# Feed-forward activation conversion: engine choice and tick schedule of the quadrant-combination step

A Trainium2 kernel in Tile, reviewed for correctness before it was run.

## The reference

~~~python
import math
import jax, jax.numpy as jnp
from jax import lax
import numpy as np
D_MODEL = 2048
BATCH = 1
SEQ = 256
DEPTH = 2
N_A_LAYERS = DEPTH // 2
N_B_LAYERS = DEPTH - N_A_LAYERS
MEM_LEN = 256
MEM_HEADS = 4
MEM_HEAD_DIM = 128
MEM_WIDTH = MEM_HEADS * MEM_HEAD_DIM
MIX_WIDTH = D_MODEL
POOL_WIDTH = MIX_WIDTH - MEM_WIDTH
POOL_WINDOWS = (2, 4, 8, 16)
N_POOL_GROUPS = len(POOL_WINDOWS)
POOL_GROUP = POOL_WIDTH // N_POOL_GROUPS
DIFF_HEAD_DIM = 64
DIFF_V_DIM = 2 * DIFF_HEAD_DIM
DIFF_HEADS = POOL_WIDTH // DIFF_V_DIM
DIFF_QK_WIDTH = DIFF_HEADS * DIFF_HEAD_DIM
DIFF_V_WIDTH = DIFF_HEADS * DIFF_V_DIM
KV_WIDTH = 2 * DIFF_QK_WIDTH + DIFF_V_WIDTH
ROPE_THETA = 500000.0
ROPE_DIM = DIFF_HEAD_DIM // 4
D_FF = 4 * D_MODEL
Q_BLOCK = 128
EPS = 1e-6
NEG_INF = -1e30
kernel_name = 'yoco_pool_diffattn_memory_hybrid'
def rms_norm(x, g):
    xf = x.astype(jnp.float32)
    y = xf * lax.rsqrt(jnp.mean(xf * xf, axis=-1, keepdims=True) + EPS)
    return (y * g.astype(jnp.float32)).astype(x.dtype)
def rope_tables(seq):
    pos = jnp.arange(seq, dtype=jnp.float32)
    inv = ROPE_THETA ** (-(jnp.arange(ROPE_DIM // 2, dtype=jnp.float32) * 2.0) / ROPE_DIM)
    ang = pos[:, None] * inv[None, :]
    return jnp.cos(ang), jnp.sin(ang)
def partial_rope(t, cos, sin):
    half = ROPE_DIM // 2
    c = cos[None, :, None, :].astype(t.dtype)
    s = sin[None, :, None, :].astype(t.dtype)
    r1, r2, rest = t[..., :half], t[..., half:ROPE_DIM], t[..., ROPE_DIM:]
    return jnp.concatenate([r1 * c - r2 * s, r1 * s + r2 * c, rest], axis=-1)
def causal_multiscale_pool(u):
    B, S, _ = u.shape
    groups = u.astype(jnp.float32).reshape(B, S, N_POOL_GROUPS, POOL_GROUP)
    csum = jnp.cumsum(groups, axis=1)
    t = jnp.arange(S)
    outs = []
    for g, w in enumerate(POOL_WINDOWS):
        cg = csum[:, :, g]
        lag = jnp.pad(cg, ((0, 0), (w, 0), (0, 0)))[:, :S]
        count = jnp.minimum(t + 1, w).astype(jnp.float32)[None, :, None]
        outs.append((cg - lag) / count)
    mean = jnp.stack(outs, axis=2)
    return (mean - groups).astype(u.dtype)
def memory_cross_attention(q, mem, mem_norm_g, w_mem_kv, mq_g, mk_g):
    B, S, _ = q.shape
    M = mem.shape[1]
    mkv = rms_norm(mem, mem_norm_g) @ w_mem_kv
    k = mkv[..., :MEM_WIDTH].reshape(B, M, MEM_HEADS, MEM_HEAD_DIM)
    v = mkv[..., MEM_WIDTH:].reshape(B, M, MEM_HEADS, MEM_HEAD_DIM)
    q = rms_norm(q.reshape(B, S, MEM_HEADS, MEM_HEAD_DIM), mq_g)
    k = rms_norm(k, mk_g)
    s = jnp.einsum('bqhd,bkhd->bhqk', q, k).astype(jnp.float32) * (MEM_HEAD_DIM ** -0.5)
    p = jax.nn.softmax(s, axis=-1).astype(v.dtype)
    o = jnp.einsum('bhqk,bkhd->bqhd', p, v)
    return o.reshape(B, S, MEM_WIDTH)
def differential_attention(q1, q2, k1, k2, v, lam):
    B, S, H, dk = q1.shape
    dv = v.shape[-1]
    nb = S // Q_BLOCK
    scale = dk ** -0.5
    key_pos = jnp.arange(S)
    def blockify(t):
        return t.reshape(B, nb, Q_BLOCK, H, dk).transpose(1, 0, 2, 3, 4)
    def one_block(args):
        q1b, q2b, start = args
        q_pos = start + jnp.arange(Q_BLOCK)
        mask = key_pos[None, :] <= q_pos[:, None]
        def probs(qb, k):
            s = jnp.einsum('bqhd,bkhd->bhqk', qb, k).astype(jnp.float32) * scale
            return jax.nn.softmax(jnp.where(mask, s, NEG_INF), axis=-1)
        a = probs(q1b, k1) - lam * probs(q2b, k2)
        return jnp.einsum('bhqk,bkhd->bqhd', a.astype(v.dtype), v)
    starts = jnp.arange(nb) * Q_BLOCK
    out = lax.map(one_block, (blockify(q1), blockify(q2), starts))
    return out.transpose(1, 0, 2, 3, 4).reshape(B, S, H, dv)
def shared_kv(x, kv_norm, w_kv, k_norm, cos, sin):
    B, S, _ = x.shape
    kv = rms_norm(x, kv_norm) @ w_kv
    k1 = kv[..., :DIFF_QK_WIDTH].reshape(B, S, DIFF_HEADS, DIFF_HEAD_DIM)
    k2 = kv[..., DIFF_QK_WIDTH:2 * DIFF_QK_WIDTH].reshape(B, S, DIFF_HEADS, DIFF_HEAD_DIM)
    v = kv[..., 2 * DIFF_QK_WIDTH:].reshape(B, S, DIFF_HEADS, DIFF_V_DIM)
    k1 = partial_rope(rms_norm(k1, k_norm), cos, sin)
    k2 = partial_rope(rms_norm(k2, k_norm), cos, sin)
    return k1, k2, v
def squared_relu_mlp(h, w1, w2):
    z = jax.nn.relu(h @ w1)
    return (z * z) @ w2
def setup_inputs(seed: int = 0) -> dict:
    key = jax.random.key(seed)
    ks = jax.random.split(key, 20)
    f32 = jnp.float32
    def nrm(k, shape, scale):
        return jax.random.normal(k, shape, f32) * scale
    def gain(k, shape, noise=0.02):
        return 1.0 + noise * jax.random.normal(k, shape, f32)
    return {
        'x': nrm(ks[0], (BATCH, SEQ, D_MODEL), 1.0),
        'mem': nrm(ks[1], (BATCH, MEM_LEN, D_MODEL), 1.0),
        'mix_norm': gain(ks[2], (DEPTH, D_MODEL)),
        'w_in': nrm(ks[3], (DEPTH, D_MODEL, MIX_WIDTH), D_MODEL ** -0.5),
        'w_out': nrm(ks[4], (DEPTH, MIX_WIDTH, D_MODEL), 0.5 * MIX_WIDTH ** -0.5),
        'mem_norm': gain(ks[5], (DEPTH, D_MODEL)),
        'w_mem_kv': nrm(ks[6], (DEPTH, D_MODEL, 2 * MEM_WIDTH), D_MODEL ** -0.5),
        'mem_q_norm': gain(ks[7], (DEPTH, MEM_HEAD_DIM)),
        'mem_k_norm': gain(ks[8], (DEPTH, MEM_HEAD_DIM)),
        'ffn_norm': gain(ks[9], (DEPTH, D_MODEL)),
        'w_ff1': nrm(ks[10], (DEPTH, D_MODEL, D_FF), D_MODEL ** -0.5),
        'w_ff2': nrm(ks[11], (DEPTH, D_FF, D_MODEL), 0.5 * D_FF ** -0.5),
        'pool_w': nrm(ks[12], (N_A_LAYERS, N_POOL_GROUPS, POOL_GROUP, POOL_GROUP), POOL_GROUP ** -0.5),
        'pool_scale': gain(ks[13], (N_A_LAYERS, POOL_WIDTH), 0.1),
        'kv_norm': gain(ks[14], (D_MODEL,)),
        'w_kv': nrm(ks[15], (D_MODEL, KV_WIDTH), D_MODEL ** -0.5),
        'k_norm': gain(ks[16], (DIFF_HEAD_DIM,)),
        'q_norm': gain(ks[17], (N_B_LAYERS, DIFF_HEAD_DIM)),
        'diff_lambda': nrm(ks[18], (N_B_LAYERS, 4, DIFF_HEAD_DIM), 0.1),
        'subln_norm': gain(ks[19], (N_B_LAYERS, DIFF_V_DIM)),
    }
def reference(x, mem, mix_norm, w_in, w_out, mem_norm, w_mem_kv, mem_q_norm, mem_k_norm,
              ffn_norm, w_ff1, w_ff2, pool_w, pool_scale, kv_norm, w_kv, k_norm, q_norm,
              diff_lambda, subln_norm):
    B, S, _ = x.shape
    cos, sin = rope_tables(S)
    sk1 = sk2 = sv = None
    for i in range(DEPTH):
        if i == N_A_LAYERS:
            sk1, sk2, sv = shared_kv(x, kv_norm, w_kv, k_norm, cos, sin)
        u = rms_norm(x, mix_norm[i]) @ w_in[i]
        if i < N_A_LAYERS:
            a = i
            pooled = causal_multiscale_pool(u[..., :POOL_WIDTH])
            token_out = jnp.einsum('bsgc,gcd->bsgd', pooled, pool_w[a]).reshape(B, S, POOL_WIDTH) * pool_scale[a]
            mem_q = u[..., POOL_WIDTH:]
        else:
            b = i - N_A_LAYERS
            lam_init = 0.8 - 0.6 * math.exp(-0.3 * i)
            q1 = u[..., :DIFF_QK_WIDTH].reshape(B, S, DIFF_HEADS, DIFF_HEAD_DIM)
            q2 = u[..., DIFF_QK_WIDTH:2 * DIFF_QK_WIDTH].reshape(B, S, DIFF_HEADS, DIFF_HEAD_DIM)
            q1 = partial_rope(rms_norm(q1, q_norm[b]), cos, sin)
            q2 = partial_rope(rms_norm(q2, q_norm[b]), cos, sin)
            lq = diff_lambda[b].astype(jnp.float32)
            lam = jnp.exp(jnp.sum(lq[0] * lq[1])) - jnp.exp(jnp.sum(lq[2] * lq[3])) + lam_init
            o = differential_attention(q1, q2, sk1, sk2, sv, lam)
            token_out = (rms_norm(o, subln_norm[b]) * (1.0 - lam_init)).reshape(B, S, DIFF_V_WIDTH)
            mem_q = u[..., 2 * DIFF_QK_WIDTH:]
        mem_out = memory_cross_attention(mem_q, mem, mem_norm[i], w_mem_kv[i], mem_q_norm[i], mem_k_norm[i])
        x = x + jnp.concatenate([token_out, mem_out], axis=-1) @ w_out[i]
        x = x + squared_relu_mlp(rms_norm(x, ffn_norm[i]), w_ff1[i], w_ff2[i])
    return x
_drawn_inputs = setup_inputs
def setup_inputs(seed=0):
    import zlib
    import numpy as np
    out = dict(_drawn_inputs(seed))
    spreads = {}
    factors = {'mix_norm': 6.318,
     'mem_norm': 8.0,
     'mem_q_norm': 8.0,
     'mem_k_norm': 8.0,
     'ffn_norm': 3.539,
     'kv_norm': 8.0,
     'k_norm': 8.0,
     'q_norm': 8.0,
     'subln_norm': 8.0}
    for name, (base, spread) in spreads.items():
        noise = np.random.default_rng([zlib.crc32(name.encode()), seed]).standard_normal(out[name].shape)
        drawn = base * np.exp(spread * noise) if base else spread * noise
        out[name] = __import__('jax').numpy.asarray(drawn.astype(out[name].dtype))
    for name, factor in factors.items():
        out[name] = (out[name] * factor).astype(out[name].dtype)
    return out
~~~

## The kernel before

This version passed the check below.

Parts that the change does not touch are left out, as marked.

~~~python
import math
from contextlib import ExitStack
import numpy as np
import concourse.bass as bass
import concourse.tile as tile
from concourse import mybir
from concourse._compat import with_exitstack
F32 = mybir.dt.float32
F32R = mybir.dt.float32r
BF16 = mybir.dt.bfloat16
AF = mybir.ActivationFunctionType
ALU = mybir.AluOpType
AX = mybir.AxisListType
PSUM = bass.MemoryType.PSUM
P = 128
T = 256
NK = 16
HEADS = 12
EPS = 1e-6
LAM_INIT = 0.8 - 0.6 * math.exp(-0.3)
NH = 725
NBLK = 5800
SLOTS, AHEAD, LOADS, KOFF, RAWS = 6, 3, 3, 2, 4
LAG = 4
CN = 0.5 ** (1.0 / 3.0)
LNC = math.log(CN)
G_MIX, G_MEM, G_FFN, G_KV = 0, 32, 64, 96
G_PS, G_MQ, G_MK, G_QN, G_KN, G_SUB = 112, 124, 126, 128, 129, 130
G_QR, G_KR = 131, 163
NPAR = 195
C_ID, C_MASK, C_COS, C_SIN, C_INV = 0, 128, 256, 288, 320
NCST = 336
NLAM = 256
WIN = (2, 4, 8, 16)
# ... lines 35 to 80 left out
class Feed:
    def __init__(self, tc, wst, wpool, rows, plan, dry):
# ... lines 83 to 93 left out
        if not dry:
            self.hi = wpool.tile([P, SLOTS * 512], F32R, name="hi_ring")
            self.lo = wpool.tile([P, SLOTS * 512], F32R, name="lo_ring")
            self.busy = [False] * (SLOTS + 4)
            self.at = 0
    def load(self, upto):
        while self.lp < min(upto, len(self.plan.loads)):
# ... lines 101 to 103 left out
            if r[0] == "N":
                n = min(1024, (self.plan.npos - 8 * r[1]) * P)
                t = self.wpool.tile([P, 1024], F32, tag="raw", bufs=RAWS, name=f"raw{h}")
            else:
                self.turn += 1
                c = self.turn % (3 + len(self.more))
                if c > 2:
                    pool, tag = self.more[c - 3]
                    self.lent[r] = tag
                    t = pool.tile([P, 1024], F32, tag=tag, name=f"slab{h}")
                else:
                    t = self.rows.tile([P, 1024], F32, tag="rows", bufs=3, name=f"slab{h}")
# ... lines 116 to 120 left out
            if r[0] == "S" and r[2] == 0:
                self.nc.gpsimd.dma_start(
                    t[:, 512:1024], self.wst[other, :, 512:1024], accum_op=ALU.add
                )
# ... lines 125 to 140 left out
    def _split(self, job, src, n):
        a = self._slots(n)
        if a is None:
            return False
        if a < SLOTS:
            hi, lo = self.hi[:, a * 512 : (a + n) * 512], self.lo[:, a * 512 : (a + n) * 512]
        else:
            which, c = divmod((a - SLOTS) * 512, 1024)
            hi, lo = (self.extra[which][:, b + c : b + c + n * 512] for b in (0, 1024))
        cast = self.nc.scalar.copy(hi, src)
        if self.pp < 2 or job[0] == "S" and job[2] == 0:
            self.tc.keep_in_program_order(cast)
        self.nc.vector.tensor_sub(lo, src, hi.bitcast(F32))
        self.split[job] = (hi, lo, range(a, a + n))
        return True
    def _prepare(self, p):
        sub, add = self.nc.vector.tensor_sub, self.nc.vector.tensor_add
        self.load(self.plan.need[p] + 1 + LOADS)
        if p[0] == "R":
            if not self._split(p, self.raw[("N", p[1])], 2):
                return False
            del self.raw[("N", p[1])]
            return True
        if p[0] == "N":
            r = ("N", p[1] // 2)
            c = p[1] % 2 * 512
            if not self._split(p, self.raw[r][:, c : c + 512], 1):
                return False
            if c:
                del self.raw[r]
            return True
        ra, rb = self.raw[("S", p[1], 0)], self.raw[("S", p[1], 1)]
        t = ra[:, 0:512]
        if p[0] == "K":
            return True
        src, n = ((ra, 2), (t, 1), (rb, 2), (rb, 2))[p[2]]
        if not self._split(p, src, n):
            return False
        if p[2] == 0:
            sub(t, t, ra[:, 512:1024])
        if p[2] == 2:
            two = rb.rearrange("p (a c) -> p a c", a=2)
            add(two, t.unsqueeze(1).to_broadcast([P, 2, 512]), two)
        if p[2] == 3:
            for r in (("S", p[1], 0), ("S", p[1], 1)):
                del self.raw[r]
                self.lent.pop(r, None)
        return True
    def fill(self, job):
        i = self.plan.where[job]
        while self.pp < min(i + 1 + self.ahead, len(self.plan.prep)):
            if not self._prepare(self.plan.prep[self.pp]):
                assert self.pp > i
                break
            self.pp += 1
    def free(self, job):
        for i in self.split.pop(job)[2]:
            self.busy[i] = False
    def skip(self, what):
        if self.dry:
            self.plan.entries.append(what)
        self.pos += what[4]
    def quad(self, what):
        job = ("N", self.pos // 4)
        if self.dry:
            self.plan.entries.append(what)
            if self.pos % 4 == 0:
                self.plan.jobs.append(job)
                if self.rows_whole:
                    self.plan.whole.add(self.pos // 8)
            return Nothing(), Nothing()
        if self.pos // 8 in self.plan.whole:
            job = ("R", self.pos // 8)
            if self.pos % 8 == 0:
                self.fill(job)
            c = self.pos // 4 % 2 * 512
            return tuple(x[:, c : c + 512] for x in self.split[job][:2])
        if self.pos % 4 == 0:
            self.fill(job)
        return self.split[job][:2]
    def block(self, what):
        hi, lo = self.quad(what)
        s = slice(self.pos % 4 * P, self.pos % 4 * P + P)
        return hi[:, s], lo[:, s]
    def used(self, n=1):
        self.pos += n
        if self.dry:
            self.plan.npos = self.pos
        elif (self.pos - 1) // 8 in self.plan.whole:
            if self.pos % 8 == 0:
                self.free(("R", self.pos // 8 - 1))
        elif self.pos % 4 == 0:
            self.free(("N", self.pos // 4 - 1))
    def slab(self, rows):
        if self.dry:
            self.plan.slabs.append(rows)
        self.slab_no += 1
        return self.slab_no - 1
    def job(self, n, j):
        job = ("S", n, j)
        if self.dry:
            self.plan.jobs.append(job)
            return Nothing(), Nothing()
        self.fill(job)
        return self.split[job][:2]
    def job_used(self, n, j):
        if not self.dry:
            self.free(("S", n, j))
STEPS = (1, 2, 3, 4, 6, 7, 8, 10)
NB = 26
PHASES = (
    ("A", 0, 2), ("B", 0, 6), ("A", 2, 11), ("B", 6, 16), ("A", 11, 21), ("B", 16, 26), ("A", 21, 32)
)
GENTLE = (1, 2, 5, 6)
LAST = len(PHASES) - 1
def ffn_plan(tiles):
    ready = {}
    for t, what in enumerate(tiles):
        if what[0] == "f" and what[1] % 2:
            ready[what[1] // 2] = t + LAG
    jobs = [(p, i, j) for p, (_, a, b) in enumerate(PHASES) for i in range(a, b) for j in range(4)]
    items = []
    turns = {}
    phase = since = 0
    for t, what in enumerate(tiles):
        room = 2 if phase == 0 or phase in GENTLE and since < 2 else 4
        since += 1
        first = len(items)
        while jobs and room and ready[jobs[0][1]] <= t and jobs[0][0] == phase:
            items.append(("s", *jobs.pop(0)))
            room -= 1
            if not jobs or jobs[0][0] != phase:
                items.append(("end", phase))
                if PHASES[phase][2] == NB:
                    turns = {61 + h: h for h in range(4)}
                phase += 1
                since = 0
                break
        if t in turns:
            assert len(items) - first > 2
            items.insert(first + 1, ("turn", turns[t]))
        items.append(what)
    assert not jobs
    return items
class Halves:
    def __init__(self, parts, n=NK // 2):
        self.parts = parts
        self.n = n
    def __getitem__(self, key):
        p, k, *rest = key
        n = self.n
        if isinstance(k, slice):
            h = k.start // n
            k = slice(k.start - n * h, k.stop - n * h)
        else:
            h, k = divmod(k, n)
        return self.parts[h][(p, k, *rest)]
@with_exitstack
def trunk(ctx: ExitStack, tc: tile.TileContext, *args):
    plan = Plan()
    none = Nothing()
    program(none, none, plan, True, *[none] * len(args))
    plan.close()
    program(ctx, tc, plan, False, *args)
    return plan.order
def program(ctx, tc, plan, dry, xT, memT, par, lam, cst, wst, yT):
    nc = tc.nc
    cp = ctx.enter_context(tc.tile_pool(name="cp", bufs=1))
    sp = ctx.enter_context(tc.tile_pool(name="sp", bufs=1))
    wp = ctx.enter_context(tc.tile_pool(name="wp", bufs=1))
    tp = ctx.enter_context(tc.tile_pool(name="tp", bufs=1))
    vp = ctx.enter_context(tc.tile_pool(name="vp", bufs=1))
    pp = ctx.enter_context(tc.tile_pool(name="pp", bufs=1, space=PSUM))
    dp = ctx.enter_context(tc.tile_pool(name="dp", bufs=1, space=bass.MemoryType.DRAM))
    nc.scalar.preload_act_table_set("natural_log_exp_and_others")
    feed = Feed(tc, wst, wp, tp, plan, dry)
    acc = {}
    pend = {}
    now = [0]
    def at(d, fn, rank=0):
        pend.setdefault(now[0] + d, []).append((rank, fn))
    def tick():
        now[0] += 1
        for _, fn in sorted(pend.pop(now[0], []), key=lambda r: r[0]):
            fn()
    def flush():
        while pend:
            tick()
    def vt(name):
        return vp.tile([P, T], F32, tag="v", bufs=6, name=name)
    def bk(tag, name, shape=(P, 512)):
        return pp.tile(list(shape), F32, tag=tag, bufs=1, name=name)
    turnm = [0]
    def mmt(name):
        turnm[0] += 1
        return bk(f"m{(turnm[0] - 1) % 3}", name)
    def stt(out, a, s, b, op0, op1, **kw):
        nc.vector.scalar_tensor_tensor(out=out, in0=a, scalar=s, in1=b, op0=op0, op1=op1, **kw)
    param = cp.tile([P, NPAR], F32, name="param")
    const = cp.tile([P, NCST - P], F32, name="const")
    def in_halves(name):
        return Halves(
            [sp.tile([P, NK // 2, 512], F32R, tag=f"S2{i}", name=f"{name}{i}") for i in "ab"]
        )
    memraw = sp.tile([P, NK, T], F32, tag="S1", name="memraw")
    def resid_part(i, name):
        if i == "a":
            both = sp.tile([P, 8, T], F32, tag="resida", name=name)
            return [both[:, 0:4, :], both[:, 4:8, :]]
        return [sp.tile([P, 4, T], F32, tag=f"resid{i}", name=name)]
    resid = Halves([x for i in "acd" for x in resid_part(i, f"resid{i}")], 4)
    gmem = cp.tile([P, NK], F32, name="gmem")
    nc.scalar.dma_start(gmem, par[:, G_MEM : G_MEM + NK])
# ... lines 354 to 372 left out
    ones_d = cp.tile([P, P], F32, name="ones_d")
    ones_h = cp.tile([P, 2], F32, name="ones_h")
    eps = cp.tile([P, 1], F32, name="eps")
    lnc = cp.tile([P, 1], F32, name="lnc")
    nc.vector.memset(ones_d, 1.0 / 2048)
    ones_r = cp.tile([P, P], F32R, name="ones_r")
    nc.vector.tensor_copy(ones_r, ones_d)
    nc.vector.memset(eps, EPS)
    nc.vector.memset(lnc, LNC)
    nc.gpsimd.memset(ones_h, 1.0 / 128)
    warm = pp.tile([P, P], F32, tag="st", bufs=1, name="warm")
    for _ in range(9):
# ... lines 385 to 397 left out
    def rough(lns, n):
        w = [cp.tile([P, 16], F32, tag="w8", bufs=8, name="rc")[:, :n] for _ in range(2)]
# ... lines 400 to 403 left out
    def rsqrt_cols(out, v, h=None):
        n = v.shape[-1]
        if h is None:
            h = rough([(slice(0, n), v, {})], n)
        w = [cp.tile([P, 16], F32, tag="w8", bufs=8, name="rc")[:, :n] for _ in range(2)]
# ... lines 409 to 411 left out
    def stat(name):
        return pp.tile([P, T], F32, tag="st", bufs=1, name=name)
# ... lines 414 to 446 left out
    def wide_step(ps, what, xs, k, i=None, w_first=False):
        i = k if i is None else i
        hi, lo = feed.quad(what)
        xh, xl = ([xs[:, k, o + t * P : o + t * P + P] for t in range(2)] for o in (0, T))
# ... lines 451 to 477 left out
    def rstd_from(name):
        st = stat("st_" + name)
        parts = tp.tile([P, 2, T], F32R, tag="rowsq", bufs=1, name="parts")
# ... lines 481 to 483 left out
        r = vp.tile([P, T], F32, tag="r_" + name, name="r_" + name)
        rsqrt(r, st)
        return r
    def columns(name):
# ... lines 488 to 493 left out
        v = cp.tile([P, 2], F32, tag="m2", bufs=12, name="cv")
        nc.vector.tensor_scalar_add(v, st[:, 0:4].rearrange("p (a b) -> p a b", b=2)[:, :, 0], EPS)
        col = cp.tile([P, 2], F32, tag="c_" + name, name="c_" + name)
        rsqrt_cols(col, v)
        col2 = cp.tile([P, 2], F32, tag="d_" + name, name="d_" + name)
        nc.vector.tensor_mul(col2, col, col)
        return col, col2
    def key_rows(ps, cols, d):
        n = 512 // d
        raw = tp.tile([P, 2, 512], F32, tag="rows", bufs=3, name="krow")
        v = vp.tile([P, 2, n], F32, tag="w16", bufs=6, name="kv")
        for t in range(2):
            nc.scalar.activation(raw[:, t, :], ps[t], AF.Copy, scale=cols[0][:, t : t + 1])
            sq = tp.tile([P, 512], F32, tag="rowsq", bufs=1, name="ksq")
# ... lines 508 to 513 left out
        y = vp.tile([P, 2 * n], F32, tag="w16", bufs=6, name="ky")
        rsqrt_cols(y, v)
        for t in range(2):
            rows = raw[:, t, :].rearrange("p (h d) -> p h d", d=d)
            yb = y[:, t * n : t * n + n].unsqueeze(2).to_broadcast([P, n, d])
            nc.vector.tensor_mul(rows, rows, yb)
        return raw
    def query_rows(ps, cols, d):
        raw = tp.tile([P, 2, 512], F32, tag="rows", bufs=3, name="qrow")
        n = 512 // d
        v = vp.tile([P, 2 * n], F32, tag="w16", bufs=6, name="qv")
        for t in range(2):
            nc.scalar.copy(raw[:, t, :], ps[t])
            sq = tp.tile([P, 512], F32, tag="rowsq", bufs=1, name="qsq")
# ... lines 528 to 537 left out
    def query_scale(v, cols):
        n = v.shape[-1] // 2
        y = vp.tile([P, 2 * n], F32, tag="y16", bufs=3, name="qy")
# ... lines 541 to 546 left out
    def rope(raw, tabs):
        rows = raw.rearrange("p t (h d) -> p t h d", d=64)
        c, s = (x.rearrange("p (t d) -> p t d", t=2).unsqueeze(2) for x in tabs)
        a = cp.tile([P, 2, 8, 16], F32, tag="rope_a", bufs=1, name="ra")
        b = vp.tile([P, 2, 8, 16], F32, tag="rope_b", bufs=1, name="rb")
        nc.vector.tensor_mul(a, rows[:, :, :, 0:16], c.to_broadcast([P, 2, 8, 16]))
        nc.vector.tensor_mul(
            b[:, :, :, 0:8], rows[:, :, :, 8:16], s[:, :, :, 0:8].to_broadcast([P, 2, 8, 8])
        )
        nc.vector.tensor_mul(
            b[:, :, :, 8:16], rows[:, :, :, 0:8], s[:, :, :, 8:16].to_broadcast([P, 2, 8, 8])
        )
        nc.vector.tensor_add(rows[:, :, :, 0:16], a, b)
    def rope_tables(g, name):
        tabs = []
        for i, c in enumerate((C_COS, C_SIN)):
            t = cp.tile([P, 32], F32, name=f"{name}{i}")
            gb = param[:, g + 16 * i : g + 16 * i + 16].unsqueeze(1).to_broadcast([P, 2, 16])
            nc.vector.tensor_mul(
                t.rearrange("p (a b) -> p a b", a=2),
# ... lines 567 to 587 left out
    def mem_query(src, gq, cols):
        q = [vp.tile([P, T], F32R, tag="v", bufs=6, name=f"mq{i}") for i in range(2)]
# ... lines 590 to 593 left out
        y = cp.tile([P, 2], F32, tag="m2", bufs=12, name="mq_y")
# ... lines 595 to 603 left out
        def root(st):
            v2 = cp.tile([P, 2], F32, tag="m2", bufs=12, name="mq_v")
# ... lines 606 to 614 left out
    def mem_head(q, y, k, v, e, pT, out, lag, tag, o_tag):
        def scores():
# ... lines 617 to 623 left out
            m = cp.tile([P, 2], F32, tag="m2", bufs=12, name="mm_max")
            nc.vector.tensor_reduce(out=m, in_=s, axis=AX.X, op=ALU.max, negate=True)
            nc.vector.tensor_mul(m, m, y)
            z = cp.tile([P, 2], F32, tag="m2", bufs=12, name="mm_sum")
# ... lines 628 to 632 left out
            def norm():
                zr = cp.tile([P, 2], F32, tag="m2", bufs=12, name="mm_rec")
# ... lines 635 to 656 left out
                    nc.tensor.matmul(
                        o, v(mb)[a], pT[:, b, mb, :],
                        start=mb + a + b == 0, stop=mb == 1 and a == 1,
                    )
            nc.scalar.copy(out[:, 0:T], o)
            nc.vector.tensor_sub(out[:, T : 2 * T], o, out[:, 0:T].bitcast(F32))
        at(lag, scores, 3)
        at(lag + 4, turn, 2)
        at(lag + 8, pv, 1)
    def mem_gain(l):
        g = cp.tile([P, 1], F32, tag=f"mqg{l}", name=f"mqg{l}")
        nc.vector.tensor_scalar_mul(g, gcol(G_MQ + l), 128.0 ** -0.5)
        return g
    def add_square(key, src, first, act=False):
        if first:
            acc[key] = vp.tile([P, T], F32, tag="acc", bufs=1, name="acc")
            nc.gpsimd.tensor_mul(acc[key], src, src)
            return
        sq = vt("psq")
        if act:
            nc.scalar.activation(sq, src, AF.Square)
        else:
            nc.gpsimd.tensor_mul(sq, src, src)
        nc.gpsimd.tensor_add(acc[key], acc[key], sq)
    def later_square(n):
        if n == 0:
            acc["x"] = vp.tile([P, T], F32, tag="acc", bufs=1, name="acc")
            nc.scalar.activation(acc["x"], resid[:, 0, :], AF.Square)
            return
        sq = vt("later")
        nc.scalar.activation(sq, resid[:, n, :], AF.Square)
        nc.vector.tensor_add(acc["x"], acc["x"], sq)
    def resid_add(ps, n):
        nc.vector.tensor_add(resid[:, n, :], resid[:, n, :], ps[:, 0:T])
        nc.vector.tensor_add(resid[:, n, :], resid[:, n, :], ps[:, T : 2 * T])
    def resid_done(n, splits, square=True):
        for dst, g in splits:
            split_gain(dst[:, n, :], resid[:, n, :], gcol(g + n))
        if square:
            add_square("x", resid[:, n, :], n == 0)
    def ffn(l, xs, tag, done):
        if l:
            za = in_halves("za1")
        else:
            za = sp.tile([P, NK, 512], F32R, tag="S1", name="za0")
        zb = sp.tile([P, NK, 512], F32R, tag=tag, name=f"zb{l}")
        room = sp.tile([P, 4096], F32, tag="big", name=f"room{l}")
        feed.rows_whole = True
        pairs = [room[:, 1024 * j : 1024 * j + 1024] for j in range(3)]
        douts = [room[:, 3072 + 512 * j : 3584 + 512 * j] for j in range(2)]
        r2, r2c = [], []
        banks = []
        downs = [0]
        spots = [x[:, 2 * j : 2 * j + 2, :] for x in (za, zb) for j in range(8)]
        kept = dp.tile([P, NK, T], F32, tag="kept", name=f"kept{l}")
        for j in (2, 3, 0, 1):
            nc.sync.dma_start(kept[:, 4 * j : 4 * j + 4, :], resid.parts[j])
        def reload(tags):
            for i in tags:
                assert f"resid{i}" not in feed.lent.values()
                for j, x in enumerate(resid_part(i, f"resid{i}{l}"), "abcd".index(i)):
                    resid.parts[j] = x
                    nc.sync.dma_start(x, kept[:, 4 * j : 4 * j + 4, :])
        feed.more = [] if dry else [(sp, f"resid{i}") for i in "cd"]
        spare = list(range(len(spots)))
        zat, sat, due = {}, {}, {}
        feed.extra = [] if dry else [
            sp.tile([P, 2048], F32R, tag=tag, name=f"slot{l}") for tag in ("half", "resida")
        ]
        def take():
            return spare.pop(0)
        def left(i, what):
            due[i].remove(what)
            if what in "AB" and not {"A", "B"} & set(due[i]):
                spare.append(sat.pop(i))
            if not due[i]:
                spare.append(zat.pop(i))
        def zs(i):
            return spots[zat[i]]
        def z(j):
            return zs(j // 2)[:, j % 2, :]
        def sit(i):
            return spots[sat[i]].rearrange("p a c -> p (a c)")
        def both(i):
            return pairs[i % 3].rearrange("p (a c) -> p a c", a=2)
        def convert(i, late):
            y = both(i)
            u, v = y[:, :, 0:T], y[:, :, T : 2 * T]
            part = pairs[i % 3].rearrange("p (a c) -> p a c", c=P)
            a11, a21, s3, s4, a12, a22, _, s2 = (part[:, c, :] for c in range(8))
            sums = pairs[i % 3].rearrange("p (a c) -> p a c", a=2)[:, :, T : 2 * T]
            def add():
                nc.vector.tensor_add(u, u, v)
            def relu():
                nc.scalar.activation(u, u, AF.Relu)
            def square():
                nc.scalar.activation(u, u, AF.Square)
            def high():
                zat[i] = take()
                due[i] = ["A"] + (["B"] if i < NB else ["N"] * 8)
                nc.scalar.copy(zs(i)[:, :, 0:T], u)
            def low():
                zz = zs(i)
                nc.vector.tensor_sub(zz[:, :, T : 2 * T], u, zz[:, :, 0:T].bitcast(F32))
            def combine():
                nc.vector.tensor_sub(s3, a21, a11)
                nc.vector.tensor_sub(
                    part[:, 6:8, :], a22.unsqueeze(1).to_broadcast([P, 2, P]), part[:, 1:3, :]
                )
                nc.vector.tensor_sub(s4, a12, s2)
            def sums_high():
                sat[i] = take()
                nc.scalar.copy(sit(i)[:, 0:512].rearrange("p (a c) -> p a c", a=2), sums)
            def sums_low():
                h, l = (sit(i)[:, c : c + 512].rearrange("p (a c) -> p a c", a=2) for c in (0, 512))
                nc.vector.tensor_sub(l, sums, h.bitcast(F32))
            steps = (add, relu, square, high, low, combine, sums_high, sums_low)
            for d, fn in zip(late, steps):
                at(d, fn)
        def narrow(ps, w, n, ks, src):
            for j in range(0, len(ks), 2):
                two = []
                for k in ks[j : j + 2]:
                    two.append((k, *feed.block((w, l, k, n, 1))))
                    feed.used()
                for k, hi, lo in two:
                    nc.tensor.matmul(ps, hi, src(k), start=k == ks[0], stop=False)
                for k, hi, lo in two:
                    nc.tensor.matmul(
                        ps[:, T : 2 * T], lo, src(k)[:, 0:T], start=False, stop=k == ks[-1]
                    )
                if j % 4 == 2:
                    tick()
        def up_tile(j, ps):
            narrow(ps, "w_ff1", j, list(range(NK)), lambda k: xs[:, k, :])
            if j == 1:
                feed.ahead = 5
                r2c.append(columns("x")[1])
                r2.append(rstd_from("x"))
                nc.scalar.activation(r2[0], r2[0], AF.Square)
            nc.scalar.copy(pairs[j // 2 % 3][:, 512 * (j % 2) : 512 * (j % 2) + 512], ps)
            if j % 2:
                convert(j // 2, (1, 1, 2, 2, 3, 4, 5, 6) if j == 63 else STEPS)
        def add_down(n, dout):
            d = dout[:, 0:T]
            nc.vector.tensor_add(d, d, dout[:, T : 2 * T])
            nc.vector.tensor_mul(d, d, r2[0])
            nc.vector.tensor_add(resid[:, n, :], resid[:, n, :], d)
        def add_two(n):
            d = room[:, 3072:4096].rearrange("p (a t) -> p a t", a=2)
            u = d[:, :, 0:T]
            nc.vector.tensor_add(u, u, d[:, :, T : 2 * T])
            nc.vector.tensor_mul(u, u, r2[0].unsqueeze(1).to_broadcast([P, 2, T]))
            nc.vector.tensor_add(resid[:, n : n + 2, :], resid[:, n : n + 2, :], u)
            done(n)
            done(n + 1)
        def down_tile(q, n, ps):
            ks = list(range(2 * NB, 4 * NK))
            if l == 1 and q == 3 and n == 7:
                narrow(ps, "w_ff2", n, ks[:-4], z)
                end = mmt("end")
                nc.scalar.copy(douts[downs[0] % 2], ps)
                add_down(n, douts[downs[0] % 2])
                for k in ks[-4:]:
                    hi, lo = feed.block(("w_ff2", l, k, n, 1))
                    zk = z(k)
                    nc.tensor.matmul(end[:, 0:T], hi, zk[:, 0:T], start=k == ks[-4], stop=False)
                    nc.tensor.matmul(end[:, 0:T], hi, zk[:, T : 2 * T], start=False, stop=False)
                    nc.tensor.matmul(end[:, 0:T], lo, zk[:, 0:T], start=False, stop=k == ks[-1])
                    feed.used()
                tick()
                for i in range(NB, 32):
                    left(i, "N")
                rest = douts[(downs[0] + 1) % 2][:, 0:T]
                nc.vector.tensor_mul(rest, end[:, 0:T], r2[0])
                nc.vector.tensor_add(resid[:, n, :], resid[:, n, :], rest)
                done(n)
                return
            narrow(ps, "w_ff2", n, ks, z)
            for i in range(NB, 32):
                left(i, "N")
            if n < 6:
                nc.scalar.copy(douts[n % 2], ps)
                if n % 2:
                    at(1, lambda: add_two(n - 1))
                return
            dout = douts[downs[0] % 2]
            downs[0] += 1
            nc.scalar.copy(dout, ps)
            def add():
                add_down(n, dout)
                if q == 3:
                    done(n)
            at(1, add)
        def bank():
            return pp.tile([P, 512], F32, tag="st", bufs=1, name="x_bank")
        def slab_jobs(p, i):
            half, begin, end = PHASES[p]
            n = feed.slab(
                [
                    [("w_ff2", l, 2 * i + k, c + 2 * (half == "A"), 4) for c in range(2)]
                    for k in range(2)
                ]
            )
            def plain(c, t):
                zk = zs(i)[:, c, :]
                return zk[:, t * P : t * P + P], zk[:, T + t * P : T + t * P + P]
            def summed(c):
                return sit(i)[:, c * P : c * P + P], sit(i)[:, 512 + c * P : 512 + c * P + P]
            sides = (
                ((0, lambda: plain(0, 0)), (1, lambda: summed(0))),
                ((2, lambda: summed(3)),),
                ((3, lambda: plain(1, 0)), (4, lambda: summed(1))),
                ((5, lambda: plain(1, 1)), (6, lambda: summed(2))),
# ... lines 871 to 885 left out
        def open_banks():
            ms = [f"m{(turnm[0] + i) % 3}" for i in range(3)]
            for p, tag in enumerate((*ms, "n0", "n1", "o", "t")):
                banks.append(bk(tag, f"p{p}"))
        part, turns, fetched, staged = {}, [], [], []
        def finish_banks(p):
            half, begin, end = PHASES[p]
            p1, p7, p6, p2, p3, p4, p5 = banks
            banks.clear()
            if p == LAST:
                upp, low = (
                    tp.tile([P, 2, 512], F32, tag="rows", bufs=3, name=f"c_{x}") for x in "ab"
                )
                x0, x2 = upp[:, 0, :], upp[:, 1, :]
            else:
                low = room[:, 3072:4096].rearrange("p (a c) -> p a c", a=2)
                x0 = tp.tile([P, 512], F32, tag="acc2", bufs=1, name="c_x")
                x2 = tp.tile([P, 512], F32, tag="rowsq", bufs=1, name="c_y")
            x3, x1 = low[:, 0, :], low[:, 1, :]
            corners = ((x0, x2), (x3, x1))
            add, sub = nc.vector.tensor_add, nc.vector.tensor_sub
            nc.scalar.copy(x0, p1)
            nc.scalar.copy(x1, p5)
            sub(x2, x0, p6)
            add(x3, x2, p7)
            add(x0, x0, p2)
# ... lines 912 to 916 left out
            sides = ((x0, 0), (x2, 1), (low, slice(2, 4)))
            old = part.get(half) if p < LAST else None
            def scale():
                for side, t in ((x0, 0), (x2, 0), (low, 1)):
# ... lines 921 to 925 left out
            def gather():
                for side, c in sides:
                    nc.gpsimd.dma_start(side, old[:, c, :], accum_op=ALU.add)
            def park():
                for side, c in sides:
                    if old is None:
                        nc.sync.dma_start(part[half][:, c, :], side)
                    else:
                        nc.gpsimd.dma_start(part[half][:, c, :], side, accum_op=ALU.add)
            def turn(h):
                c = 2 * h + 8 * (half == "A")
# ... lines 937 to 966 left out
            if not whole:
                if old is None:
                    part[half] = dp.tile([P, 4, 512], F32, tag=f"part{half}", name=f"part{l}{p}")
# ... lines 970 to 983 left out
        def go(some):
            for at_, what in some:
                if what[0] == "s":
# ... lines 987 to 999 left out
                    if (p, i, j) == (LAST, 27, 3):
                        for t in range(2):
                            fetched.append(spots[take()])
                            nc.sync.dma_start(
                                fetched[t].bitcast(F32), part["A"][:, 2 * t : 2 * t + 2, :]
                            )
                    if (p, i, j) == (LAST, 28, 3):
# ... lines 1007 to 1036 left out
    big = sp.tile([P, 4096], F32, tag="big", name="big0")
    half = sp.tile([P, 2048], F32R, tag="half", name="half0")
# ... lines 1039 to 1046 left out
    mems = sp.tile([P, NK, 512], F32R, tag="S0", name="mems0")
# ... lines 1048 to 1052 left out
    def two_squares(key, src, k):
        two = src[:, k : k + 2, :].rearrange("p a t -> p (a t)")
        if k == 0:
            acc[key] = tp.tile([P, 2 * T], F32, tag="acc2", bufs=1, name="acc2")
            nc.scalar.activation(acc[key], two, AF.Square)
            return
        sq = tp.tile([P, 512], F32, tag="rowsq", bufs=1, name="sq2")
        nc.scalar.activation(sq, two, AF.Square)
        nc.vector.tensor_add(acc[key], acc[key], sq)
        if k == NK - 2:
            both, acc[key] = acc[key], vp.tile([P, T], F32, tag="acc", bufs=1, name="acc")
# ... lines 1064 to 1088 left out
    pooled = sp.tile([P, NK, 512], F32R, tag="S1", name="pooled")
# ... lines 1090 to 1094 left out
    mv = [tp.tile([P, 2, 512], F32R, tag="rows", bufs=3, name="mv0"), pooled[:, 12:14, :]]
# ... lines 1096 to 1099 left out
    cat = sp.tile([P, NK, 512], F32R, tag="S0", name="cat0")
# ... lines 1101 to 1103 left out
    ld = cp.tile([P, 2], F32, tag="m2", bufs=12, name="ld")
# ... lines 1105 to 1108 left out
    le = cp.tile([P, 2], F32, tag="m2", bufs=12, name="le")
    nc.scalar.activation(le, ld, AF.Exp)
    nlam = cp.tile([P, 1], F32, name="nlam")
# ... lines 1112 to 1127 left out
    mq0 = [
        tp.tile([P, 4, T], F32R, tag="rows", bufs=3, name="mq0"),
# ... lines 1130 to 1143 left out
    def group_u(g):
# ... lines 1145 to 1164 left out
        def mean():
            stt(res, cur[:, :, 16:], 1.0 / w, up[:, :, 16:], ALU.mult, ALU.subtract)
            inv = const[:, C_INV - P : C_INV - P + w].unsqueeze(1).to_broadcast([P, 3, w])
            nc.vector.tensor_mul(res[:, :, 0:w], cur[:, :, 16 : 16 + w], inv)
            nc.vector.tensor_sub(res[:, :, 0:w], res[:, :, 0:w], up[:, :, 16 : 16 + w])
# ... lines 1170 to 1185 left out
    def out_tiles(l, cat, lead, ks, fx, between):
        first = [mmt("wo") for _ in range(3)]
        for i, part in enumerate(lead):
            for n in range(3):
                a_part(first[n], "w_out", l, n, part, cat, first=i == 0, last=False)
        between()
        for n in range(NK):
# ... lines 1193 to 1216 left out
    def mem_again(p):
        mraw[p] = wp.tile([P, 4, T], F32, tag="raw", bufs=RAWS, name="memraw1")
        nc.sync.dma_start(mraw[p], memT[:, 4 * p : 4 * p + 4, :])
    def mem_ring(k):
        if k == 0:
            mraw["ring"] = sp.tile([P, 4, 512], F32R, tag="half", name="mring")
# ... lines 1223 to 1232 left out
    x_mx = sp.tile([P, NK, 512], F32R, tag="S0", name="x_mx")
# ... lines 1234 to 1237 left out
    kv = sp.tile([P, 4096], F32, tag="big", name="big1")
# ... lines 1239 to 1256 left out
    mv1 = tp.tile([P, 2, 512], F32, tag="rows", bufs=3, name="mv1")
    for t in range(2):
        nc.scalar.activation(mv1[:, t, :], vps[t], AF.Copy, scale=mem_c[0][:, t : t + 1])
    cat1 = sp.tile([P, NK, 512], F32R, tag="S1", name="cat1")
# ... lines 1261 to 1272 left out
    qcol = cp.tile([P, 1], F32, name="qcol")
# ... lines 1274 to 1295 left out
    att = sp.tile([P, 4096], F32, tag="S2a", name="att")
# ... lines 1297 to 1304 left out
    mkv = sp.tile([P, 2, 2, 1024], F32R, tag="S2b", name="mkv")
    pT1 = []
    def split_mem(i, src):
# ... lines 1308 to 1311 left out
        if i:
            pT1.append(tp.tile([P, 2, 2, T], F32R, tag="rows", bufs=3, name="pT1"))
# ... lines 1314 to 1318 left out
    qodd = sp.tile([P, 4, 512], F32R, tag="half", name="qodd")
# ... lines 1320 to 1327 left out
    def turn_queries(rows, i, block, spot):
# ... lines 1329 to 1345 left out
        both = wp.tile([P, 2, 512], F32R, tag="raw", bufs=RAWS, name="both")
# ... lines 1347 to 1353 left out
    gsub = cp.tile([P, 1], F32, name="gsub")
    nc.vector.tensor_scalar_mul(gsub, gcol(G_SUB), 1.0 - LAM_INIT)
    idb = cp.tile([P, P], BF16, name="idb")
    nc.vector.tensor_copy(idb, ident)
    mkb = cp.tile([P, P], BF16, name="mkb")
# ... lines 1359 to 1361 left out
    def diff_head(h, q, y, lag):
# ... lines 1363 to 1365 left out
        ez = vp.tile([P, 2], F32, tag="m4", bufs=6, name="ez")
        def scores():
            s1 = bk("n0", "s1", (P, 2, T))
            s0 = bk("n1", "s0", (P, 2, P))
            for s, n in ((s1, T), (s0, P)):
                for i in range(2):
# ... lines 1372 to 1376 left out
                    if i == 0:
                        nc.tensor.matmul(
                            s[:, :, n - P : n], idb, mkb.unsqueeze(1).to_broadcast([P, 2, P]),
                            start=False, stop=False,
                        )
            mx = vp.tile([P, 4], F32, tag="m4", bufs=6, name="mx")
            z = vp.tile([P, 4], F32, tag="m4", bufs=6, name="z")
# ... lines 1384 to 1394 left out
            def norm():
                z0, z1 = (z.rearrange("p (t m) -> p t m", m=2)[:, :, m] for m in range(2))
                zr = cp.tile([P, 2], F32, tag="m2", bufs=12, name="zr")
                nc.vector.reciprocal(zr, z1)
                zl = cp.tile([P, 2], F32, tag="m2", bufs=12, name="zl")
# ... lines 1400 to 1414 left out
        def pv():
# ... lines 1416 to 1420 left out
            ss = cp.tile([P, 2], F32, tag="m2", bufs=12, name="o_ss")
# ... lines 1422 to 1430 left out
            def norm():
                v = cp.tile([P, 2], F32, tag="m2", bufs=12, name="o_v")
                stt(v, ss, 1.0 / P, ez, ALU.mult, ALU.add)
                yo = cp.tile([P, 2], F32, tag="m2", bufs=12, name="o_y")
# ... lines 1435 to 1476 left out
    fx1 = sp.tile([P, NK, 512], F32R, tag="S0", name="fx1")
# ... lines 1478 to 1483 left out
    left = {n: NK for n in range(5)}
    for n, part in parts + [(n, range(NK)) for n in range(5, NK)]:
        first = n not in opened
        if first:
            opened[n] = bk(spots[n % 5], "wo")
        left[n] = left.get(n, NK) - len(part)
        a_part(opened[n], "w_out", 1, n, part, cat1, first=first, last=left[n] == 0)
        if left[n] == 0:
            resid_add(opened[n], n)
# ... lines 1493 to 1532 left out
def kernel(**inputs):
# ... lines 1534 to 1546 left out
    args = [
        nc.dram_tensor(n, v.shape, mybir.dt.from_np(v.dtype), kind="ExternalInput").ap()
        for n, v in arrays.items()
    ]
    args.append(nc.dram_tensor("in_w", (NH, P, 1024), F32, kind="ExternalInput").ap())
    args.append(nc.dram_tensor("out_y", (P, NK, T), F32, kind="ExternalOutput").ap())
# ... lines 1553 to 1572 left out
~~~

## The change

Each pair of up-projection tiles is converted in eight delayed steps: add, relu, square, high/low split, quadrant differences, and the high/low split of those differences. The change moves the quadrant differences from the vector engine to GpSimd for every pair except the last, which needs the quick path. Because GpSimd is slower, the differences start earlier, at tick 4 instead of 7. The high split of the differences starts one tick later, at tick 9 instead of 8. This should take work off the vector engine without delaying the matmuls that consume the results.

~~~diff
--- before.py
+++ after.py
@@ -245,9 +245,9 @@
         return self.split[job][:2]
     def job_used(self, n, j):
         if not self.dry:
             self.free(("S", n, j))
-STEPS = (1, 2, 3, 4, 6, 7, 8, 10)
+STEPS = (1, 2, 3, 4, 6, 4, 9, 10)
 NB = 26
 PHASES = (
     ("A", 0, 2), ("B", 0, 6), ("A", 2, 11), ("B", 6, 16), ("A", 11, 21), ("B", 16, 26), ("A", 21, 32)
 )
@@ -757,14 +757,13 @@
                 nc.scalar.copy(zs(i)[:, :, 0:T], u)
             def low():
                 zz = zs(i)
                 nc.vector.tensor_sub(zz[:, :, T : 2 * T], u, zz[:, :, 0:T].bitcast(F32))
+            sub = nc.gpsimd.tensor_sub if late is STEPS else nc.vector.tensor_sub
             def combine():
-                nc.vector.tensor_sub(s3, a21, a11)
-                nc.vector.tensor_sub(
-                    part[:, 6:8, :], a22.unsqueeze(1).to_broadcast([P, 2, P]), part[:, 1:3, :]
-                )
-                nc.vector.tensor_sub(s4, a12, s2)
+                sub(s3, a21, a11)
+                sub(part[:, 6:8, :], a22.unsqueeze(1).to_broadcast([P, 2, P]), part[:, 1:3, :])
+                sub(s4, a12, s2)
             def sums_high():
                 sat[i] = take()
                 nc.scalar.copy(sit(i)[:, 0:512].rearrange("p (a c) -> p a c", a=2), sums)
             def sums_low():
~~~

## The check

The check is the build for the chip, then a run in the instruction-level simulator with its race detector on. The run must end, and the outputs must be finite and agree with the reference within bounds. The ways it can end:

A. it passes
B. a data race: two accesses to the same memory (SBUF, PSUM or DRAM) that nothing orders, a PSUM bank conflict among them
C. a semaphore race: a wait that different increments can meet, or an increment or clear that is not ordered with a wait and can change what the wait sees
D. deadlock or hang: instructions wait on each other for ever, whether the build finds the cycle, the simulator stops, or the run times out
E. NaN or inf turns up in an output or on the way
F. wrong values: finite, but they differ from the reference by more than the check allows
G. a read of memory that was never written or still holds another tile's data, or an access out of bounds
H. the build refuses the kernel: no space, an operand or instruction that the hardware rules do not allow, or a check of the builder such as low-precision accumulation
I. the chip stops the program with an error

## The review, before the run

**Step order (most at risk).** `steps` pairs with `STEPS = (1, 2, 3, 4, 6, 4, 9, 10)`, so `combine` now runs at tick 4, before `low` at tick 6.
- With 128-column blocks, `u` is blocks 0, 1, 4, 5 (a11, a21, a12, a22). `v` and `sums` are blocks 2, 3, 6, 7.
- `combine` reads only `u` blocks and its own results, and writes only blocks 2, 3, 6, 7.
- `v` is last read by `add` at tick 1, and `u` is final after `square` at tick 3.
- `high` and `low` read `u` and write `zs(i)`, so they share no written byte with `combine`. Running it before `low` changes no value.
- At tick 4 the stable sort by rank keeps `high` ahead of `combine`, and either order would do.

**Inside `combine`.** s3 = a21 − a11. The broadcast subtraction then gives block 6 = a22 − a21 and block 7 = a22 − s3. Last, s4 = a12 − s2, with s2 being block 7. The order is as before. No output overlaps its own inputs (blocks 6:8 against 5 and 1:3). The read-after-write chain is now GpSimd to GpSimd, and Tile tracks it. The kernel already relies on such a chain in `add_square`, where `sq` and `acc` pass between GpSimd instructions.

**Cross-engine edges.** ScalarE's `square` feeds GpSimd, and GpSimd feeds ScalarE's `sums_high` and VectorE's `sums_low`. All are views of the tile `room`, so Tile emits the waits. There are no hand-written semaphores here.

**Reuse of `pairs`.** There are three buffers. `convert(i)` is called after tile 2i+1, and pair i+3 first writes the same buffer after tile 2i+6. `narrow` ticks four times per 16-block tile, so 20 ticks lie between against a last step at 10. The traced order is right, and Tile guards the write-after-read.

**Readiness of sums.** `ready` is `t + LAG` with LAG = 4, so at least three tiles lie between: 12 ticks in the up section. For pair 30 they are tiles 62, 63 and one down tile of 12 blocks, 4 + 4 + 3 = 11. The last step is still 10. A consumer of `summed` reads both halves, so it already had to follow `sums_low`. Delaying `sums_high` to 9 cannot expose an unset `sat[i]`.

**Spot allocation.** `take()` for the sums comes one tick later, with releases unchanged, so no more spots are held at once and `spare.pop(0)` cannot newly run dry. The next pair's `high` comes at relative tick 12, after 9. Pair 31's `high` comes at relative tick 10 from pair 30, also after 9. A different spot would still be ordered by Tile through `za` and `zb`.

**Deadlock.** `combine` opens no tile. The order of first writes per tag is unchanged, and the dependencies among steps are the same. GpSimd also issues accumulating DMAs for slabs, but Tile emits an instruction only after its predecessors. The new GpSimd work therefore adds no slot cycle, only possible waiting.

**Legality.** All operands are F32 in SBUF; the Trainium skill's PSUM page bars GpSimd only from PSUM. The zero-step broadcast in `in0` is the same access pattern VectorE used. The shared VectorE/GpSimd port described in the skill's SBUF page is an exclusive lock, so it costs time only.

**Selection and dry run.** `late is STEPS` is an identity test on the very object `up_tile` passes. The tuple for `j == 63` selects VectorE with unchanged delays. The dry pass only looks up one more attribute on `Nothing`, and other GpSimd calls already do the same.

**Numerics.** The same fp32 subtractions run in the same order, so results should not move.

**Least trust.** The broadcast `sub(part[:, 6:8, :], ...)` on GpSimd deserves the least trust. No other GpSimd instruction in the shown code takes a broadcast operand.

A 93%, B 1%, C 0.5%, D 2%, E 0.5%, F 1%, G 0.5%, H 1%, I 0.5%

Forecast: A.

## The result

The version passed the check.

## An earlier try

An earlier version of this change read memory that it had not written, or went out of bounds:

~~~text
RuntimeError: Attempt to read data for sbuf tensor za0_2623 (id: 225) accessed memory that's potentially conflicting with
  - pooled_537 (line 1088, id: 62)
~~~

From that version to this one:

~~~diff
--- before.py
+++ after.py
@@ -240,19 +240,19 @@
         job = ("S", n, j)
         if self.dry:
             self.plan.jobs.append(job)
             return Nothing(), Nothing()
         self.fill(job)
         return self.split[job][:2]
     def job_used(self, n, j):
         if not self.dry:
             self.free(("S", n, j))
-STEPS = (1, 2, 3, 4, 7, 4, 12, 13)
+STEPS = (1, 2, 3, 4, 6, 4, 9, 10)
 NB = 26
 PHASES = (
     ("A", 0, 2), ("B", 0, 6), ("A", 2, 11), ("B", 6, 16), ("A", 11, 21), ("B", 16, 26), ("A", 21, 32)
 )
 GENTLE = (1, 2, 5, 6)
 LAST = len(PHASES) - 1
 def ffn_plan(tiles):
     ready = {}
     for t, what in enumerate(tiles):
~~~

## Which parts matter

Each of these was run through the same check:

- the change without its part at lines 249 to 249 (from `STEPS = (1, 2, 3, 4, 6, 7, 8, 10)`) of the kernel before: passed the check
- the change without its part at lines 761 to 766 (from `def combine():`) of the kernel before: passed the check

## Why

**The bound that matters is ticks before the first consumer.** `at` and `tick` fix the order in which code is traced. A step set too many ticks ahead is traced after the matmul that needs it. Tile cannot add a dependency on a write that comes later in the code.

`ready[what[1] // 2] = t + LAG` with `LAG = 4` puts the first slab job of pair i no earlier than just before the fourth tile after its odd tile. Three tiles lie between. In an up tile, `narrow` runs j = 0, 2, …, 14 and ticks on `j % 4 == 2`, so four times. Three up tiles give 12 ticks. `convert` is called after its own tile's last tick, so, where three up tiles lie between and nothing else ticks, a step at delay 12 or less is traced before that first job, and a step at 13 is not. The new tuple ends `9, 10`, which leaves two ticks to spare.

**The earlier try sits on the other side of that bound.** Only the tuple differed: `(1, 2, 3, 4, 7, 4, 12, 13)`. At 12, `sums_high` runs `sat[i] = take()` and writes the first 512 columns of the spot. At 13, `sums_low` would write the second 512. The first job's sides include `summed(0)`, which reads `sit(i)[:, 512 + c * P : 512 + c * P + P]`.

For pair 0, the odd tile is 1 and the job comes before tile 5, if the plan opens with up tiles in order. The low half is then unwritten. `spare` hands out the `za` spots first, so `sat[0]` lies in `za0`, which shares tag `S1` with `pooled`. The tool's "Attempt to read data for sbuf tensor za0_2623" conflicting with `pooled_537` fits this. The message does not name the reading instruction, so the exact read is counted, not shown.

**Combining before the low split.** `low` reads `u` and the spot's high half, and writes the spot's low half. `combine` reads blocks of `u` and its own results, and writes blocks 2, 3, 6 and 7. The last other use of those blocks before `combine` is `v` in `add`, at tick 1. So tick 4 against tick 6 changes no value. The run with the old `combine` on VectorE and the new tuple passed, which confirms the order alone is harmless. Moving `combine` to tick 2 would put it before `square` and give finite wrong sums (not run).

**GpSimd instead of VectorE.** The chain s3, then the pair of blocks 6 and 7, then s4 stays in that order, and all operands are F32 views of `room` in SBUF. Tile sees the accesses and orders ScalarE's `square` before it and `sums_high` after it. The run with the GpSimd `combine` and the old tuple passed, so the broadcast operand is accepted by the build and gives right values. Issuing the broadcast subtraction before s3 would read the old `v` in block 2 (not run).

**Last pair and buffers.** `late is STEPS` is true for every pair but the one whose odd tile is 63, which keeps its short tuple on VectorE. If three 12-block down tiles follow it and nothing else ticks, they give only 9 ticks, so the 10 in `STEPS` would be too late there (not run). The three `pairs` buffers leave 20 ticks before reuse.

**Not settled.** Delay 12 with the low split also at or below 12 was not run, nor 11. The tile list and part of the job code are left out, so the margin for pair 30 near the end of the up section is not fixed here. No run shows whether the change is faster.

## On a chip

The pass shows order and values in the simulator, not speed. The Trainium skill's SBUF page says a GpSimd instruction that reads SBUF and a VectorE instruction with two SBUF inputs contend for an exclusive port, so how far the move helps on a chip is open. The stale-read hazard between GpSimd cores on the skill's GPSIMD page needs one core to read partitions another wrote; these subtractions keep each partition to itself, by the code, and nothing shown ran on a chip.

## The review in hindsight

The forecast was right. The step that decided it was "at least three tiles lie between: 12 ticks in the up section", set against "The last step is still 10". The earlier try, with its last step at 13, failed in the way that count predicts.

The review closed the reorder soundly by listing the blocks that `combine` and `low` touch, and the run with only the new tuple agrees.

Its ranking was less good. It gave the least trust to the broadcast subtraction on GpSimd, and the run with the old tuple shows that part passing alone. The risky place was the schedule: the earlier try, which put `low` one tick later and both halves of the sums split three ticks later, failed. The review held the right numbers but gave them one middle paragraph. It did not say how the failure would look: a low half read before its write, in a tile whose bytes last belonged to another. Its 11 ticks for pair 30 also assume a tile order that the shown code does not fix.

## What to carry to other kernels

Where a kernel delays work by a count of ticks, that count sets the traced order, and automatic dependencies cannot repair a write traced after its read. When a delay grows, count the ticks up to the earliest consumer of each step's output and compare every step with its own consumer, the last step of the chain included: here a last step at 10 passed and one at 13 failed, against a counted bound of 12. When steps change places, list the bytes each reads and writes; here neither step writes a byte that the other reads or writes.
